# A change to a kernel

A Trainium2 kernel in raw Bass. Each change is traced through the code before it is run; then its result is given, and at the end why.

## The inputs

From the reference program:

~~~python
D_MODEL = 1024
BATCH = 1
SEQ = 512
DEPTH = 2
GRID_W = 64
CTX_LEN = 256
Q_BLOCK = 128
EPS = 1e-6
ROPE_BASE = 10000.0
H_A = 8
Q_LORA = 384
KV_LORA = 256
NOPE_A = 64
ROPE_A = 32
V_A = 64
H_B = 4
DH_B = 64
V_B = 2 * DH_B
D_FF = 2816
CONV_W = 3
QKV_B = H_B * 2 * DH_B
IN_W = Q_LORA + KV_LORA + ROPE_A + 3 * QKV_B + 2 * D_MODEL
A_HEADS = 8
HEAD_DIM = 64
A_WIDTH = A_HEADS * HEAD_DIM
IDX_HEADS = 4
IDX_DIM = 64
TOPK_MAX = 256
ATTN_SCALE = HEAD_DIM ** -0.5
IDX_SCALE = (IDX_DIM ** -0.5) * (IDX_HEADS ** -0.5)
ROPE_THETA = 500000.0
ROT_DIM = HEAD_DIM // 4
B_HEADS = 4
B_DK = 32
B_DV = 64
B_KWIDTH = B_HEADS * B_DK
B_VWIDTH = B_HEADS * B_DV
GATE_RANK = 16
GATE_TAU = 16.0
CHUNK = 64
POOL_WINDOWS = (2, 4, 8, 16)
C_GROUPS = 4
C_GROUP_DIM = 64
C_WIDTH = C_GROUPS * C_GROUP_DIM
MIX_WIDTH = A_WIDTH + B_VWIDTH + C_WIDTH
IN_WIDTH = sum(SPLIT_SIZES)
CONV_WIDTH = 3
_drawn_inputs = setup_inputs
def setup_inputs(seed=0):
    out = dict(first_inputs(seed))
    for name, value in second_inputs(seed + 1).items():
        if name != "x":
            out[name + "_2"] = value
    return out
def setup_inputs(seed=0):
    import zlib
    import numpy as np
    out = dict(_drawn_inputs(seed))
    spreads = {}
    factors = {'g_mix': 5.568,
     'g_ffn': 3.047,
     'g_q': 8.0,
     'g_kv': 8.0,
     'lam_q1': 4.593,
     'lam_k1': 4.801,
     'lam_q2': 4.577,
     'lam_k2': 5.167,
     'g_sub': 4.843,
     'conv_b': 4.653,
     'b_gate_2': 8.0,
     'gla_norm_g_2': 5.886,
     'norm2_g_2': 2.749,
     'conv_b_2': 6.677,
     'final_norm_g_2': 2.842}
    for name, (base, spread) in spreads.items():
        noise = np.random.default_rng([zlib.crc32(name.encode()), seed]).standard_normal(out[name].shape)
        drawn = base * np.exp(spread * noise) if base else spread * noise
        out[name] = __import__('jax').numpy.asarray(drawn.astype(out[name].dtype))
    for name, factor in factors.items():
        out[name] = (out[name] * factor).astype(out[name].dtype)
    return out
~~~

## The kernel

This version passes the check below. Parts that the changes do not touch are left out, as marked.

~~~python
import math
import numpy as np
import concourse.bass as bass
import concourse.mybir as mybir
from concourse.alu_op_type import AluOpType as ALU
P = 128
D = 1024
DC = D // P
CTX, SEQ = 256, 512
TOK = CTX + SEQ
LAYERS = 2
EPS = 1e-6
# ... lines 13 to 15 left out
H_B, DH_B = 4, 64
# ... lines 17 to 20 left out
MODS = 6 * DC
HEADS, HD = 8, 64
# ... lines 23 to 30 left out
HALVES = (256, 128, 64, 32, 16)
QT = SEQ // P
NORM_BANK = 7
TILE_COLS = P
SLAB_TILES = 8
SLAB = SLAB_TILES * TILE_COLS
RAW_SLOTS, SPLIT_SLOTS = 2, 2
# ... lines 38 to 47 left out
    at, n = {}, 0
# ... lines 49 to 58 left out
        at[name] = (n, width)
# ... lines 60 to 66 left out
HALF = FC // 2
BOTH_DOWN = HALF * DC // SLAB_TILES
# ... lines 69 to 75 left out
ADA_GROUPS = ([(0, m) for m in range(2 * DC)], [(0, m) for m in range(2 * DC, MODS)],
              [(1, m) for m in range(2 * DC, MODS)], [(1, m) for m in range(2 * DC)])
ADA_VECTORS = (2, 2, 1, 2)
ADA_SLOTS = (0, 2, 6, 8)
# ... lines 80 to 83 left out
ADA_AFTER = {**{n: 2 for n in range(2, 8)}, 8: 1, 9: 1, **{n: 2 for n in range(10, 15)}, 21: 5, 22: 3}
# ... lines 85 to 89 left out
    return sum(len(range(slot, len(tiles), slots)) for tiles, slots in zip(ADA_GROUPS[1:group], ADA_SLOTS[1:])
               if slot < slots)
class Count:
    def __init__(self, n=0):
        self.n, self.i, self.per = n, None, 0
    def add(self, k=1):
        self.n += k
        return self
    def now(self, back=0, times=1):
        v = (self.n - back) * times
        return v if self.i is None else self.i * (self.per * times) + v
    def enter(self, i, per):
        self.i, self.per, self.start = i, per, self.n
    def leave(self, turns):
        assert self.n == self.start + self.per, (self.n, self.start, self.per)
        self.i, self.n = None, self.start + self.per * turns
# ... lines 106 to 115 left out
        for c, _ in self.counts:
# ... lines 117 to 119 left out
BOTH = [(0, CTX), (CTX, SEQ)]
LAT = [(CTX, SEQ)]
def roped(tiles):
    events, pending = [], None
    for name, groups, rope in tiles:
        events += [("gemm", name, g) for g in groups]
        if pending is not None:
            events.append(("rot", pending, None))
        pending = name if rope else None
    if pending is not None:
        events.append(("rot", pending, None))
    return events
def tile_of(name, groups):
    return [("gemm", name, g) for g in groups]
def lora_events(l):
    G = groups_of(l)
    events = [e for m in range(3) for e in tile_of(("cq", m), G)]
# ... lines 137 to 143 left out
def up_events(l):
    G = groups_of(l)
    after = {("qr", 0): ("dq", 3), ("qr", 1): ("qr", 0), ("qn", 0): ("qr", 1)}
    events = []
# ... lines 148 to 160 left out
    for kind, name, g in units:
# ... lines 162 to 165 left out
    total, done, at = sum(w for w, _ in pieces), 0.0, 0
# ... lines 167 to 185 left out
    kind, m = name
    if kind in ("qr", "qn"):
# ... lines 188 to 191 left out
def plain(*names):
    return [("gemm", name, g) for name in names for g in LAT]
GATE_ROW, KEY_ROW = 32, 64
IN2_INDEX = (plain(("qi", 0), ("qi", 1), "kgw") + [("rot", ("qi", 0), None), ("rot", ("qi", 1), None)]
# ... lines 196 to 203 stand in the diff
          for l in range(LAYERS)]
POOL_SLABS = [range(n + 5, n + 20) for n in IN2_AT]
# ... lines 206 to 210 left out
def build(nc, wstream, ada_w, c_in, params, x_in, rope_tab, pos_in, cnt_in, ada_first, c_cols, out):
    from contextlib import ExitStack
    ctx = ExitStack()
    with ctx:
# ... lines 215 to 240 left out
        def ph(name, kb, shape, dt=F32):
            return sb(name, shape, dt, at=PH + int(kb * KB))
# ... lines 243 to 254 left out
        SEQS = (TOK, SEQ)
# ... lines 256 to 269 left out
        rot = [[ph(f"rot{l}{i}", a + 2 * i, [P, SEQ]) for i in range(2)] for l, a in enumerate((127, 135))]
# ... lines 271 to 293 left out
        h2 = ph("h2", 0, [P, 2, DC, SEQ], F32R)
# ... lines 295 to 307 left out
        qa = ph("qa", 32, [P, 4, SEQ])
        ka = ph("ka", 40, [P, 4, SEQ])
        va = ph("va", 48, [P, QT, 512])
# ... lines 311 to 315 left out
        rb = ph("rb", 70, [P, 2, SEQ])
# ... lines 317 to 325 left out
        cos2 = ph("cos2", 81, [P, SEQ])
        sin2 = ph("sin2", 83, [P, SEQ])
# ... lines 328 to 335 left out
        att_diag = [ph(f"att_diag{i}", a, [P, SEQ]) for i, a in enumerate((97, 125, 141, 127))]
        tmp = [ph(f"tmp{i}", 130 + 2 * i, [P, SEQ]) for i in range(4)]
        pos = ph("pos", 126, [P, SEQ], I32)
        win = [ph(f"win{i}", 138 + 4.125 * i, [P, 2, PAD + SEQ]) for i in range(2)]
        cnt = ph("cnt", 122, [P, 2, SEQ])
# ... lines 341 to 353 stand in the diff
            return par[rows, a + j:a + j + w]
        def banks(b, n):
            return ps[:, b:b + 2, :].rearrange("p b n -> p (b n)")[:, 0:n]
# ... lines 357 to 359 left out
        raw_ready = [sem(f"raw_ready{i}") for i in range(RAW_SLOTS)]
        hi_split = sem("hi_split")
        split_done = sem("split_done")
        slab_used = sem("slab_used")
# ... lines 364 to 367 left out
        ada_ready = [sem(f"ada_ready{i}") for i in range(max(ADA_SLOTS))]
# ... lines 369 to 375 left out
        acc_taken = sem("acc_taken")
# ... lines 377 to 383 left out
        full_ready = sem("full_ready")
        hi_ready = sem("hi_ready")
# ... lines 386 to 390 left out
        rot_done = sem("rot_done")
# ... lines 392 to 402 left out
        o_ready = sem("o_ready")
        o_taken = sem("o_taken")
# ... lines 405 to 431 left out
        def _(sp):
# ... lines 433 to 435 left out
            def reload(turn, s):
                sp.wait_ge(split_done, turn * RAW_SLOTS + (s + 1 - RAW_SLOTS))
# ... lines 438 to 442 left out
            def load_c(group):
                sp.wait_ge(ada_space, group)
                sp.dma_start(ada_c[group][:, :, :], c_in[:, 0:ADA_VECTORS[group], :]).then_inc(c_loaded, 16)
            def load_tile(group, n):
# ... lines 447 to 449 left out
                sp.dma_start(ada_t[group][n % slots][:, :], ada_w[first + n]).then_inc(ada_ready[n % slots], 16)
# ... lines 451 to 461 left out
            end = max(ADA_AFTER) + 3 + RAW_SLOTS - (max(ADA_AFTER) + 3) % RAW_SLOTS
# ... lines 463 to 470 left out
            for group, first in ((2, DOWN_AT[0]), (3, DOWN_AT[1])):
                load_turns(end // RAW_SLOTS, first // RAW_SLOTS)
                ahead, tiles, n = first + RAW_SLOTS, len(ADA_GROUPS[group]), 0
                end = -(-(ahead + BOTH_DOWN) // RAW_SLOTS) * RAW_SLOTS
                for g in range(first // RAW_SLOTS * RAW_SLOTS, end):
                    reload(g // RAW_SLOTS, g % RAW_SLOTS)
# ... lines 477 to 483 stand in the diff
                assert n == tiles
            load_turns(end // RAW_SLOTS, N_SLABS // RAW_SLOTS)
# ... lines 486 to 490 left out
        def _(pe):
            slab, res, sq, hl = Count(), Count(), Count(), Count()
            items, outs, norms, added = Count(), Count(), Count(), Count()
            def open_slab():
                slab.add()
                pe.wait_ge(split_done, slab.now())
                return split[:, (slab.n - 1) % SPLIT_SLOTS]
            owner = {}
            def open_acc(n, bank=None):
                res.add()
                if bank is not None:
                    if bank in owner:
                        pe.wait_ge(acc_taken, owner[bank])
                    owner[bank] = res.n
                    return ps[:, bank, 0:n]
                if res.n > ACC_BANKS or res.i is not None:
                    pe.wait_ge(acc_taken, res.now(back=ACC_BANKS))
                return ps[:, (res.n - 1) % ACC_BANKS, 0:n]
            def product(o, w, t, a, first, last):
                wh, wl = (w[:, j, t * P:(t + 1) * P] for j in range(2))
                nc.tensor.matmul(o, wh, a[0], start=first, stop=False)
                nc.tensor.matmul(o, wh, a[1], start=False, stop=False)
                return nc.tensor.matmul(o, wl, a[0], start=False, stop=last)
            def gemm(w, t0, K, act, g, closes, bank=None, signal=acc_ready):
                o = open_acc(g[1], bank)
                for k in range(K):
                    mm = product(o, w, t0 + k, act(k, g), k == 0, k == K - 1)
                if closes:
                    mm.then_inc(slab_used, 1)
                else:
                    mm.then_inc(signal, 1)
            def rotate(perm, src, after, bank=None):
                pe.wait_ge(acc_taken, after)
                o = open_acc(SEQ, bank)
                nc.tensor.matmul(o, col(perm, 0, P), src, start=True, stop=True).then_inc(acc_ready, 1)
            def norm(segs, sums, heads=1):
                tiles = norm_sums(segs, sums, heads)
                norm_spread(0, tiles, heads)
            def norm_sums(segs, sums, heads=1):
                norms.add()
                if norms.n > 1:
                    pe.wait_ge(var_ready, norms.now(back=1))
                weight = col("ones") if heads == 1 else col("headsum", 0, P)[:, 0:P:DV]
                tiles = [[c0 + t * P for c0, n in groups for t in range(n // P)] for _, groups in segs]
# ... lines 535 to 563 left out
            def own(t):
                return lambda k, g: (t[:, 0, k, 0:g[1]], t[:, 1, k, 0:g[1]])
# ... lines 566 to 661 left out
            def mla(l):
# ... lines 663 to 674 left out
                G = groups_of(l)
# ... lines 676 to 678 left out
                        placed["tiles"] = norm_sums([(3, own_tokens(l, G)), (2, BOTH)], sumL[l])
                    elif what == "spread":
                        norm_spread(0, placed["tiles"])
# ... lines 682 to 785 left out
                def fill(i, part):
                    for kind, name, g, k in fills[i][part]:
                        if kind == "rot":
                            rotate(perm(name), src(name), at[name], bank=NORM_BANK)
                            rots.add()
                            continue
                        if k == 0:
                            if name not in at:
                                at["w"] = open_slab()
                            at["o"] = open_acc(g[1], NORM_BANK)
                            at[name] = res.n
                        mm = product(at["o"], at["w"], k, cols(h_hl)(k, g), k == 0, k == DC - 1)
                        if k == DC - 1:
                            mm.then_inc(slab_used if closes_slab(name, g) else acc_ready, 1)
# ... lines 800 to 843 left out
            def wait_rot():
                pe.wait_ge(rot_done, rots.now())
# ... lines 846 to 860 left out
            def mixed(l):
                G = groups_of(l)
# ... lines 863 to 908 left out
            def chunk_norm(groups, sums, first=0):
                tiles = [(c0 - first) // P + t for c0, n in groups for t in range(n // P)]
# ... lines 911 to 961 left out
            def ffn_both():
                chunk_norm(BOTH, sumN[0])
                for half in range(2):
# ... lines 965 to 972 left out
                    for m in range(DC):
                        os = [open_acc(g[1]) for g in BOTH]
                        for k in range(HALF):
# ... lines 976 to 980 left out
                            for o, g in zip(os, BOTH):
                                mm = product(o, w, t % SLAB_TILES, wide(k, g), k == 0, k == HALF - 1)
                                if g == BOTH[-1] and t % SLAB_TILES == SLAB_TILES - 1:
                                    mm.then_inc(slab_used, 1)
# ... lines 985 to 990 left out
            def in2(l):
                src = {"qa": qa, "ka": ka, "qi": qi}
                def projections(events, at=None):
                    project(events, lambda name: (0, DC, True, True, LAT[-1]), lambda name: own(h2),
                            lambda name: "perm_2",
                            lambda name: ki[:, :] if name == "ki" else src[name[0]][:, name[1], :], layer=l, at=at)
# ... lines 997 to 1004 left out
            def index_logits(t, h):
# ... lines 1006 to 1008 left out
                pe.wait_ge(rot_done, rots.now() + INDEX_ROTS)
# ... lines 1010 to 1014 left out
            def gla(l):
                for c in range(2):
                    pe.wait_ge(pool_ready, l + 1)
                    o = open_acc(SEQ)
                    nc.tensor.matmul(o, col(f"w_pool{l}", c * P, P), tmp[c][:, :], start=True, stop=True).then_inc(acc_ready, 1)
                pe.wait_ge(acc_taken, res.now())
                pe.wait_ge(qk_ready, (l + 1) * 10)
                def products(p):
# ... lines 1023 to 1031 left out
                    for lev in (4, 2, 3):
                        half = HALVES[lev]
                        for j in range(QT):
                            for k0 in (0,) if lev != 3 else (0, 2 * half):
                                for h in heads:
                                    if lev == 4:
                                        mm = block_product(h, 2, j * P, lev, j * P, P, j * P, P)
                                    else:
# ... lines 1040 to 1051 stand in the diff
                        v = vb[:, j, h * DV:(h + 1) * DV]
                        mm = nc.tensor.matmul(o[:, j * P:(j + 1) * P], v, att_diag[h][:, j * P:(j + 1) * P],
                                              start=j == 0, stop=j == QT - 1)
                        if j < QT - 1:
                            at = (0, 4 * P, 3 * P)[j]
                            nc.tensor.matmul(o[:, (j + 1) * P:SEQ], v, att_off_t[h][:, at:at + (QT - 1 - j) * P],
# ... lines 1058 to 1069 stand in the diff
                        r = slice(HD * a, HD * a + HD)
                        mm = nc.tensor.matmul(ps[:, 2 * (i % 2) + a, 0:(t + 1) * P], qa[r, j, t * P:(t + 1) * P],
                                              ka[r, j, 0:(t + 1) * P], start=True, stop=True)
                    mm.then_inc(s_ready, 1)
                def turn_maps(i):
# ... lines 1075 to 1078 left out
                    for a in range(2):
                        for k in range(t + 1):
                            mm = nc.tensor.transpose(ps[:, 4 + a, k * P:(k + 1) * P], p2[i % 3][:, a, k * P:(k + 1) * P],
                                                     col("ident", 0, P))
                    mm.then_inc(t_ready, 1)
                def value(i):
                    j, t = STEPS_2[i]
                    pe.wait_ge(t_taken, items.now() + i + 1)
                    pe.wait_ge(o_taken, outs.now() + max(i - 1, 0))
# ... lines 1088 to 1106 stand in the diff
                normed.add(n)
                exped.add(2 * n)
                outs.add(n)
                maps.add(2 * n)
            def mixed2(l):
                pe.wait_ge(o_taken, outs.now())
                tiles = norm_sums([(1, [(0, SEQ)])] * 2, sumG, heads=2)
# ... lines 1114 to 1135 left out
        def _(act):
            res, acc, slab, sq, full = Count(), Count(), Count(), Count(), Count()
            norms, squared, rots, items, outs = (Count() for _ in range(5))
            merges, steps, idx, spreads = (Count() for _ in range(4))
            cut = Count()
            copy = ACT.Copy
            def take(n, closes, bank=None):
                res.add()
                if closes:
                    slab.add()
                    act.wait_ge(slab_used, slab.now())
                else:
                    acc.add()
                    act.wait_ge(acc_ready, acc.now())
                return ps[:, (res.n - 1) % ACC_BANKS if bank is None else bank, 0:n]
            def bring(dst, src, func=copy, closes=False, **kw):
                nc.scalar.activation(dst, src, func, **kw).then_inc(acc_taken, 1)
                if closes:
                    split_high()
            def split_high():
# ... lines 1156 to 1159 left out
                act.wait_ge(raw_ready[n % RAW_SLOTS], n // RAW_SLOTS * 16 + 16)
                if n >= SPLIT_SLOTS:
                    act.wait_ge(slab_used, n - SPLIT_SLOTS + 1)
                nc.scalar.activation(split[:, n % SPLIT_SLOTS, 0, :], raw[:, n % RAW_SLOTS, :], copy).then_inc(hi_split, 1)
            def pass_slab():
                slab.add()
                act.wait_ge(slab_used, slab.now())
# ... lines 1167 to 1171 left out
            def squares(src, chunks, groups, first, ring):
                act.wait_ge(acc_taken, res.now())
                c = span(groups)
                for k in range(chunks):
                    dst = first
                    if k:
                        squared.add()
                        dst = ring[squared.n % 2]
                        if squared.n > 2:
                            act.wait_ge(sq_summed, squared.now(back=2))
                    nc.scalar.activation(dst[:, c], src(k), ACT.Square).then_inc(sq_ready, 1)
# ... lines 1183 to 1187 left out
            def square_part(m, g, sums, ring, first=0):
                res.add()
                act.wait_ge(acc_taken, res.now())
                dst = sums
                if m:
                    squared.add()
                    dst = ring[squared.n % 2]
# ... lines 1195 to 1197 left out
            def raise_chunk(m, gains, double=False):
# ... lines 1199 to 1203 left out
                for i in range(2 if double else 1):
                    dst = sumR[i]
                    if m:
                        squared.add()
                        dst = sqR[squared.n % 2]
# ... lines 1209 to 1230 left out
            def span(groups):
                return slice(groups[0][0], groups[-1][0] + groups[-1][1])
# ... lines 1233 to 1267 left out
            def mla(l):
                G = groups_of(l)
# ... lines 1270 to 1330 left out
                def fill(i, part):
                    for kind, name, g, k in fills[i][part]:
                        if k == DC - 1:
                            settle(l, kind, name, g, bank=NORM_BANK)
# ... lines 1335 to 1372 left out
            def mixed(l):
                G = groups_of(l)
# ... lines 1375 to 1474 left out
            def ffn_both(l):
# ... lines 1476 to 1478 left out
                def tile(m, j):
                    full.add()
                    convs.add()
                    act.wait_ge(full_ready, full.now(back=2))
# ... lines 1483 to 1488 left out
                    act.wait_ge(full_ready, full.now())
                    nc.scalar.activation(gw_hl[:, 0, m, :], cbw[:, :], copy).then_inc(hi_ready, 1)
                for half in range(2):
# ... lines 1492 to 1494 left out
                    for m in range(DC):
# ... lines 1496 to 1498 left out
                        if half == 0:
                            res.add(len(BOTH))
                            if m == DC - 1:
                                pass_slab()
                                act.wait_ge(acc_taken, res.now())
# ... lines 1504 to 1509 left out
            def in2(l):
                act.dma_start(cnt[:, :, :], cnt_in).then_inc(rope_in, 16)
                dsts = {"qa": qa, "ka": ka, "qi": qi, "rb": rb}
                whole = {"qb": qb, "kb": kb}
                z, t = tmp[2][:, :], tmp[3][:, :]
                inv = lambda t: rstd[:, (QT if l == 0 else 0) + t:(QT if l == 0 else 0) + t + 1]
                def gemm(name):
                    o = take(SEQ, True)
                    if name == "kgw":
                        nc.scalar.activation(ki[KEY_ROW:P, :], o[KEY_ROW:P, :], copy)
                        nc.scalar.activation(ki[0:P - KEY_ROW, :], o[KEY_ROW:P, :], copy)
                        nc.scalar.activation(wi_rows[0:IDX_HEADS, :], o[0:IDX_HEADS, :], copy, scale=IDX_SCALE)
                        r = slice(GATE_ROW, GATE_ROW + GATE_RANK)
                        bring(wi_rows[r, :], o[r, :], closes=True)
                    elif isinstance(name, str):
                        bring(whole[name][:, :], o, closes=True)
                    elif name[0] == "uc":
                        bring(uc[:, name[1], PAD:], o, closes=True)
                    elif name[0] == "qa":
# ... lines 1529 to 1535 stand in the diff
                        elif kind == "gemm":
                            gemm(name)
                        elif kind == "turn":
                            o = take(QT * IDX_HEADS, False).rearrange("p (t h) -> p t h", h=IDX_HEADS)
                            for t in range(QT - 1):
                                nc.scalar.activation(wi[:, t, :], o[:, t, :], ACT.Identity, scale=inv(t))
                            bring(wi[:, QT - 1, :], o[:, QT - 1, :], ACT.Identity, scale=inv(QT - 1))
                        elif kind == "gate":
                            bring(z, take(SEQ, False), ACT.Identity, bias=col(f"b_gate{l}"))
                        else:
                            o = take(SEQ, False)
                            if j >= 2:
                                act.wait_ge(rot_done, rots.now() + j - 1)
# ... lines 1549 to 1557 stand in the diff
                    roots(QT, QT)
                projections(IN2_INDEX[1:2], 0)
                take_spread(*((rs_x, rs_in) if l == 0 else (rs_in,)))
                projections(IN2_INDEX[2:], 0)
                projections(IN2_PLAIN, INDEX_ROTS)
                act.wait_ge(acc_taken, res.now())
                step(nc.scalar.activation(t, z, ACT.Abs))
                pass_slab()
                step(nc.scalar.activation(t, t, ACT.Exp, scale=-1.0))
                pass_slab()
                nc.scalar.activation(t, t, ACT.Ln, bias=col("ones", 0)).then_inc(gate_ln, 1)
# ... lines 1569 to 1578 stand in the diff
                        nc.scalar.activation(buf[:, lev, :], buf[:, lev, :], ACT.Exp, scale=sign / GATE_TAU).then_inc(lev_e, 1)
            def index_relu(t, h):
                nk = (t + 1) * P
                idx.add()
                act.wait_ge(idx_ready, idx.now())
                if idx.n > 2 * IDX_HEADS:
                    act.wait_ge(score_step, idx.now() - 2 * IDX_HEADS)
# ... lines 1586 to 1595 stand in the diff
                    mix_high(k)
                for p in range(2):
                    pairs.add()
                    act.wait_ge(att_ready, pairs.now())
# ... lines 1600 to 1605 stand in the diff
                n = len(STEPS_2)
                def exps(i):
                    nk, st = (STEPS_2[i][1] + 1) * P, stat[:, i % 2, :]
                    for a in range(2):
                        act.wait_ge(s_max, maxed.now() + 2 * i + a + 1)
                        p = p2[i % 3][:, a, 0:nk]
                        nc.scalar.activation(p, p, ACT.Exp, bias=st[:, a:a + 1], scale=-1.0,
                                             accum_out=st[:, 2 + a:3 + a]).then_inc(p_ready, 1)
# ... lines 1614 to 1627 stand in the diff
                        exps(i + 2)
# ... lines 1629 to 1634 stand in the diff
            def mixed2(l):
                roots(2 * 2 * QT)
                for k in (4, 5):
                    full.add()
                    act.wait_ge(full_ready, full.now())
# ... lines 1640 to 1660 left out
        def _(dve):
            res, vs, sqs, norms, his, added, ada = (Count() for _ in range(7))
            outs, silus, merges = Count(), Count(), Count()
            idx, pairs, levels, measured, tables = Count(), Count(), Count(), Count(), Count()
            rots, spreads, scored, exped = (Count() for _ in range(4))
            cut = Count()
            def split_low(k=1):
# ... lines 1668 to 1687 left out
            def v(ins):
                vs.add()
                ins.then_inc(v_step, 1)
                dve.wait_ge(v_step, vs.now())
            def span(groups):
                return slice(groups[0][0], groups[-1][0] + groups[-1][1])
# ... lines 1694 to 1708 left out
            def reciprocal_roots(segs, heads=1):
# ... lines 1710 to 1712 left out
                for _, groups, n_feat in segs:
                    tiles = sum(n for _, n in groups) // P
# ... lines 1715 to 1731 left out
            def low(src, dst, shift=None):
                dve.wait_ge(hi_ready, his.add().now())
                if shift is None:
                    ins = nc.vector.tensor_tensor(dst[1], src, dst[0].bitcast(F32), ALU.subtract)
                else:
                    for c, value in shift:
                        ins = nc.vector.scalar_tensor_tensor(dst[1][:, c], src[:, c], value, dst[0][:, c].bitcast(F32),
                                                             ALU.add, ALU.subtract)
                ins.then_inc(hl_ready, 1)
# ... lines 1741 to 1874 left out
            def rope(dst, rotated, cos, sin):
                v(nc.vector.tensor_tensor(rotated, rotated, sin, ALU.mult))
                v(nc.vector.tensor_tensor(dst, dst, cos, ALU.mult))
                return nc.vector.tensor_tensor(dst, dst, rotated, ALU.add)
# ... lines 1879 to 1950 left out
                def fill(i):
                    for part in fills[i]:
                        for kind, name, g, k in part:
                            if k == DC - 1:
                                settle(l, kind, name, g)
# ... lines 1956 to 2000 left out
            def mixed(l):
                G = groups_of(l)
# ... lines 2003 to 2056 left out
                for m in range(DC):
                    for g in G:
                        closes = g == G[-1]
# ... lines 2060 to 2093 left out
            def take_scaled(dst, slab, factors):
                res.add()
                dve.wait_ge(slab_used, slab + 1)
                nc.vector.tensor_tensor(dst, ps[:, (res.n - 1) % ACC_BANKS, :], factors, ALU.mult).then_inc(acc_taken, 1)
                dve.wait_ge(acc_taken, res.now())
            def take_residual(m, g, gate, slab):
# ... lines 2100 to 2102 left out
                else:
                    dve.wait_ge(slab_used, slab + 1)
# ... lines 2105 to 2109 left out
                ins.then_inc(acc_taken, 1)
                dve.wait_ge(acc_taken, res.now())
# ... lines 2112 to 2139 left out
            def ffn_both(l):
# ... lines 2141 to 2143 left out
                def tile(m, j, chunk):
                    split_low()
                    res.add(2)
                    dve.wait_ge(acc_taken, res.now())
# ... lines 2148 to 2150 left out
                    dve.wait_ge(acc_taken, res.now())
# ... lines 2152 to 2154 left out
                    nc.vector.tensor_tensor(cbw[:, :], saw[:, :], cbw[:, :], ALU.mult).then_inc(full_ready, 1)
                    low(cbw[:, :], [gw_hl[:, p, chunk, :] for p in range(2)])
                for half in range(2):
# ... lines 2158 to 2162 left out
                    group, closed, done = 2 + half, 0, 0
                    free_place()
                    for m in range(DC):
                        for t in range(m * HALF, (m + 1) * HALF):
                            if t % SLAB_TILES == SLAB_TILES - 1 and t < DC * HALF - 1:
# ... lines 2168 to 2177 stand in the diff
                        for g in BOTH:
                            closes = m == DC - 1 and g == BOTH[-1]
                            take_residual(m, g, mod[:, l, 5 * DC + m, lat_col(g)],
                                          DOWN_AT[half] + BOTH_DOWN - 1 if closes else None)
# ... lines 2182 to 2207 left out
            def in2(l):
                dsts = {"qa": qa, "ka": ka, "qi": qi}
                def results(events, j, beside=None):
                    for kind, name, g in events:
# ... lines 2212 to 2216 left out
                        elif kind == "rot":
                            dve.wait_ge(acc_taken, res.now())
                            dst = ki[:, :] if name == "ki" else dsts[name[0]][:, name[1], :]
                            rope(dst, rot2[j % 2][:, :], cos2[:, :], sin2[:, :]).then_inc(rot_done, 1)
                            if beside is not None:
                                beside(j)
# ... lines 2223 to 2232 stand in the diff
                    second_roots()
                results(IN2_INDEX[1:2], 0)
# ... lines 2235 to 2237 left out
                nc.vector.tensor_tensor(cos2[:, :], cos_t[:, :], rs_in[:, :], ALU.mult).then_inc(tab_made, 1)
                nc.vector.tensor_tensor(sin2[:, :], sin_t[:, :], rs_in[:, :], ALU.mult).then_inc(tab_made, 1)
# ... lines 2240 to 2245 left out
                dve.wait_ge(acc_taken, res.now())
# ... lines 2247 to 2292 left out
            def distances(lev):
# ... lines 2294 to 2302 left out
                nc.vector.tensor_scalar(qd[:, lev, :], z, limit, None, ALU.min).then_inc(lev_d, 1)
                nc.vector.tensor_scalar(kd[:, lev, :], z, -limit, None, ALU.max).then_inc(lev_d, 1)
                measured.add(2)
            def decayed(lev):
                levels.add(2)
                dve.wait_ge(lev_e, levels.now())
                nc.vector.scalar_tensor_tensor(qd[:, lev, :], qb[:, :], DK ** -0.5, qd[:, lev, :], ALU.mult, ALU.mult)\
# ... lines 2310 to 2316 stand in the diff
                    mix_low(k)
                causal = col("gla_mask", 0, P).unsqueeze(1).to_broadcast([P, QT, P])
                blocks = lambda t: t.rearrange("p (j i) -> p j i", i=P)
                dve.wait_ge(rot_done, rots.now())
                for p in range(2):
                    pairs.add()
                    dve.wait_ge(att_ready, pairs.now())
                    for h in range(2):
# ... lines 2325 to 2330 stand in the diff
                    t = STEPS_2[i][1]
                    nk, st = (t + 1) * P, stat[:, i % 2, :]
# ... lines 2333 to 2343 left out
                        ins = nc.vector.tensor_scalar(p, p, st[:, 4 + a:5 + a], None, ALU.mult)
                    ins.then_inc(p_normed, 1)
# ... lines 2346 to 2358 stand in the diff
                        maxima(i + 2)
                    if i:
# ... lines 2361 to 2366 stand in the diff
                exped.add(2 * n)
                outs.add(n)
            def mixed2(l):
                segs = [(1, [(0, SEQ)], DV)] * 2
                add_squares(segs, sumG, None)
                reciprocal_roots(segs, heads=2)
                silus.add()
# ... lines 2374 to 2382 stand in the diff
                    take_residual(m, LAT[0], None, OUT2_AT[l] + m)
                    split_low()
                    raised_low(m, lambda m: col(f"norm2{l}", m), 1)
# ... lines 2386 to 2401 left out
        def _(pool):
            steps = Count()
            def v(ins):
                steps.add()
                ins.then_inc(g_step, 1)
                pool.wait_ge(g_step, steps.now())
            def split_low(n):
                pool.wait_ge(hi_split, n + 1)
                nc.gpsimd.tensor_tensor(split[:, n % SPLIT_SLOTS, 1, :], raw[:, n % RAW_SLOTS, :],
                                        split[:, n % SPLIT_SLOTS, 0, :].bitcast(F32), ALU.subtract).then_inc(split_done, 1)
            def window(g, width):
                last, to, back = uc if g == 0 else win[(g - 1) % 2], win[g % 2], width // 2
# ... lines 2414 to 2418 left out
            for l in range(LAYERS):
# ... lines 2420 to 2429 left out
                pool.wait_ge(acc_taken, result)
# ... lines 2431 to 2453 left out
                for n, t in enumerate((qb, kb)):
                    pool.wait_ge(acc_taken, result + n + 1)
# ... lines 2456 to 2537 left out
def weight_stream(a):
    stream = np.zeros((N_SLABS, P, SLAB_TILES, P), np.float32)
    at = [0]
    def slab(tiles):
        for j, t in enumerate(tiles):
            stream[at[0], :, j, 0:t.shape[1]] = t
        at[0] += 1
    def rows(w, cols):
        return [w[k * P:(k + 1) * P, cols] for k in range(w.shape[0] // P)]
    def span(c0, n=P):
        return slice(c0, c0 + n)
# ... lines 2549 to 2560 left out
    def ffn_halves(up, down):
        for half in range(2):
# ... lines 2563 to 2565 left out
            part = down[half * HALF * P:(half + 1) * HALF * P]
            tiles = [t for m in range(DC) for t in rows(part, span(m * P))]
# ... lines 2568 to 2585 left out
        slab([t for j in range(H_A // 2) for t in rows(kn, span(j * P))])
# ... lines 2587 to 2608 left out
    for l in range(LAYERS):
# ... lines 2610 to 2614 left out
        parts[:, span(GATE_ROW, GATE_RANK)] = w[:, span(2628, GATE_RANK)]
        parts[:, span(KEY_ROW, HD)] = w[:, span(1792, HD)]
        slab(rows(parts, span(0)))
        for c0 in (2644, 2772, 1860, 1988, 2372, 2500):
# ... lines 2619 to 2626 stand in the diff
    assert at[0] == USED_SLABS, (at[0], USED_SLABS)
    return stream.reshape(N_SLABS, P, SLAB)
# ... lines 2629 to 2662 left out
~~~

## The check

Each version is built for the chip and then run in the instruction-level simulator with its race detector on. The run must end, and the outputs must be finite and agree with the reference within bounds. A version can fail by a data race, a semaphore race, a deadlock, NaN or inf, wrong values, a read of memory that it has not written, or a refusal by the build. The simulator fills memory that was never written with NaN and refuses most reads of bytes that still belong to an earlier tile.

## Change 1, to the kernel above

~~~diff
--- before.py
+++ after.py
@@ -196,8 +196,19 @@
              + plain(("uc", 0)) + [("rot", "ki", None), ("turn", "wi", None)])
 IN2_PLAIN = (plain(("uc", 1)) + indexed(1) + plain("qb") + indexed(2) + plain("kb") + indexed(3)
              + plain(("rb", 0), ("rb", 1)) + [("gate", "z", None)])
-IN2_ROPED = roped([((name, m), LAT, True) for name in ("qa", "ka") for m in range(HEADS * HD // P)])
-INDEX_ROTS, IN2_ROTS = 3, 3 + 2 * HEADS * HD // P
+IN2_ROPED = roped([((name, m), LAT, True) for m in range(2) for name in ("qa", "ka")])
+INDEX_ROTS, IN2_ROTS = 3, 3 + 4
+LATE_PAIR, LAST_PAIR = 2, 3
+def late_pieces(i):
+    if i < 4:
+        return [[("gemm", ("qa", LAST_PAIR), 2 * i)], [("gemm", ("qa", LAST_PAIR), 2 * i + 1)]]
+    if i == 4:
+        return [[("rot", ("qa", LAST_PAIR), 0)], [("gemm", ("ka", LAST_PAIR), 0), ("gemm", ("ka", LAST_PAIR), 1)]]
+    if i < 8:
+        return [[("gemm", ("ka", LAST_PAIR), 2 * i - 8)], [("gemm", ("ka", LAST_PAIR), 2 * i - 7)]]
+    return [[("rot", ("ka", LAST_PAIR), 0)] if i == 8 else [], []]
+def late_ends(i):
+    return [(kind, name) for part in late_pieces(i) for kind, name, k in part if kind == "rot" or k == DC - 1]
 STEPS_2 = [(j, t) for j in range(HEADS // 2) for t in range(QT)]
 MIX_ORDER = (6, 7, 0, 1, 2, 3, 4, 5)
 IN2_AT = [LAYERS * (MIX_SLABS + OUT_SLABS) + BOTH_SLABS + FFN_SLABS + l * (IN2_SLABS + OUT_SLABS + FFN_SLABS)
@@ -341,13 +352,14 @@
         rot2 = [ph(f"rot2{i}", 126 + 2 * i, [P, SEQ]) for i in range(2)]
         gcum = ph("gcum", 94, [P, SEQ])
         ones2 = ph("ones2", 96, [P, SEQ])
-        mix = ph("mix", 0, [P, DC, SEQ])
+        mix = [ph(f"mix{k}", a, [P, SEQ]) for k, a in enumerate((134, 136, 134, 136, 130, 132, 143, 145))]
+        rot3 = [ph(f"rot3{i}", 56 + 2 * i, [P, SEQ]) for i in range(2)]
         sumG = [ph(f"sumG{i}", 94 + 2 * i, [P, SEQ]) for i in range(2)]
         unG = [ph(f"unG{i}", 98 + 2 * i, [P, SEQ]) for i in range(2)]
         p2 = [ph(f"p2{i}", 102 + 4 * i, [P, 2, SEQ]) for i in range(3)]
         pT2 = [ph(f"pT2{i}", 114 + 4 * i, [P, 2, SEQ]) for i in range(2)]
         top8 = ph("top8", 108, [P, 8])
-        mix_hl = [ph(f"mix_hl{k}", a, [P, 2, SEQ], F32R) for k, a in enumerate((78, 82, 122, 126, 56, 66, 62, 74))]
+        mix_hl = [ph(f"mix_hl{k}", a, [P, 2, SEQ], F32R) for k, a in enumerate((122, 142.5, 78, 82, 56, 66, 62, 74))]
         ps = ctx.enter_context(nc.psum_tensor("ps", [P, 8, BANK], F32))
         def col(name, j=0, w=1, rows=slice(0, P)):
             a, _ = COLS[name]
@@ -477,7 +489,7 @@
                     if g == ahead:
                         load_c(group)
                     if g >= ahead:
-                        upto = ADA_SLOTS[group] + tiles * max(g - ahead - RAW_SLOTS, 0) // (BOTH_DOWN - 3)
+                        upto = ADA_SLOTS[group] + tiles * max(g - ahead - RAW_SLOTS, 0) // (BOTH_DOWN - 4)
                         for _ in range(min(upto, tiles) - n):
                             load_tile(group, n)
                             n += 1
@@ -1040,12 +1052,17 @@
                                         mm = block_product(h, 2, j * P + k0 + half, lev, j * P + k0, half,
                                                            j * P + k0 + half, half, k0)
                     mm.then_inc(att_ready, 1)
+                whole = lambda k, g: own(h2)(k, (0, SEQ))
                 products(0)
+                gemm(open_slab(), 0, DC, whole, (0, SEQ), True, bank=6)
                 pe.wait_ge(att_off, pairs.now() + 1)
                 pe.wait_ge(att_masked, pairs.now() + 1)
                 products(1)
                 pairs.add(2)
+                rotate("perm_2", qa[:, LATE_PAIR, :], owner[6], bank=7)
+                gemm(open_slab(), 0, DC, whole, (0, SEQ), True, bank=6)
             def gla_values(p):
+                pe.wait_ge(acc_taken, owner[6 + p])
                 for j in range(QT):
                     for h in (2 * p, 2 * p + 1):
                         o = ps[DV * (h % 2):DV * (h % 2) + DV, 6 + p, :]
@@ -1058,12 +1075,26 @@
                                              start=False, stop=False)
                 mm.then_inc(o_ready, 1)
             def dsa(l):
-                wait_rot()
                 n = len(STEPS_2)
+                late = {"qa": qa, "ka": ka}
+                at = {}
                 pe.wait_ge(att_off, pairs.now())
                 pe.wait_ge(att_masked, pairs.now())
+                def fill(i, part):
+                    for kind, name, k in late_pieces(i)[part]:
+                        if kind == "rot":
+                            rotate("perm_2", late[name[0]][:, name[1], :], owner[7], bank=7)
+                            continue
+                        if k == 0:
+                            at["w"], at["o"] = open_slab(), open_acc(SEQ, 7)
+                        mm = product(at["o"], at["w"], k, own(h2)(k, (0, SEQ)), k == 0, k == DC - 1)
+                        if k == DC - 1:
+                            mm.then_inc(slab_used, 1)
                 def scores(i):
                     j, t = STEPS_2[i]
+                    if t == 0 and j != 1:
+                        rots.add(2 if j else 0)
+                        wait_rot()
                     if i >= 2:
                         pe.wait_ge(s_max, maps.now() + 2 * (i - 1))
                     for a in range(2):
@@ -1088,19 +1119,25 @@
                     for k in range(t + 1):
                         for a in range(2):
                             h = 2 * j + a
-                            mm = nc.tensor.matmul(ps[HD * a:HD * a + HD, 6 + i % 2, 0:P], va[:, k, h * HD:(h + 1) * HD],
+                            mm = nc.tensor.matmul(ps[HD * a:HD * a + HD, 6, P * (i % 2):P * (i % 2 + 1)],
+                                                  va[:, k, h * HD:(h + 1) * HD],
                                                   pT2[i % 2][:, a, k * P:(k + 1) * P], start=k == 0, stop=k == t)
                     mm.then_inc(o_ready, 1)
                 scores(0)
                 scores(1)
+                rotate("perm_2", ka[:, LATE_PAIR, :], owner[6], bank=7)
                 for p in range(2):
                     gla_values(p)
                 outs.add(2)
                 for i in range(n):
                     if i + 2 < n:
                         scores(i + 2)
+                    if i == 0:
+                        pe.wait_ge(o_taken, outs.now())
+                    fill(i, 0)
                     if i:
                         value(i - 1)
+                    fill(i, 1)
                     turn_maps(i)
                 value(n - 1)
                 items.add(n)
@@ -1529,7 +1566,8 @@
                         bring(qa[:, name[1], :], o, closes=True, scale=-HD ** -0.5)
                     else:
                         bring(dsts[name[0]][:, name[1], :], o, closes=True)
-                def projections(events, j, beside=None):
+                def projections(events, j, beside=()):
+                    beside = list(beside)
                     for kind, name, g in events:
                         if kind == "idx":
                             index_relu(*name)
@@ -1549,9 +1587,9 @@
                             else:
                                 act.wait_ge(tab_made, 2 * (l + 1))
                             bring(rot2[j % 2][:, :], o)
-                            if beside is not None:
-                                beside(j)
                             j += 1
+                        if beside:
+                            decays(*beside.pop(0))
                 projections(IN2_INDEX[:1], 0)
                 roots(QT)
                 if l == 0:
@@ -1569,10 +1607,10 @@
                 pass_slab()
                 token_major(QT, 512, 1, lambda t: va[:, t, :], inv)
                 token_major(QT, 256, 2, lambda t: vb[:, t, :], inv)
-                projections(IN2_ROPED, INDEX_ROTS, beside=lambda j: decays(j - INDEX_ROTS))
+                projections(IN2_ROPED, INDEX_ROTS, beside=((0, 1), (2,), (3,), (4,)))
                 rots.add(IN2_ROTS)
-            def decays(lev):
-                if 0 <= lev < len(HALVES):
+            def decays(*levs):
+                for lev in levs:
                     for buf, sign in ((qd, 1.0), (kd, -1.0)):
                         levels.add()
                         act.wait_ge(lev_d, levels.now())
@@ -1586,10 +1624,25 @@
                 nc.scalar.activation(relu[t % 2][h][:, 0:nk], ps[:, ACC_BANKS + h, 0:nk], ACT.Relu).then_inc(relu_ready, 1)
             pairs, levels = Count(), Count()
             def mix_high(k):
-                nc.scalar.activation(mix_hl[k][:, 0, :], mix[:, k, :], copy).then_inc(hi_ready, 1)
+                nc.scalar.activation(mix_hl[k][:, 0, :], mix[k][:, :], copy).then_inc(hi_ready, 1)
+            def late_tile(name):
+                kind, j = name
+                bank = 6 if j == LATE_PAIR else 7
+                o = take(SEQ, True, bank)
+                if kind == "qa":
+                    bring(qa[:, j, :], o, closes=True, scale=-HD ** -0.5)
+                else:
+                    bring(ka[:, j, :], o, closes=True)
+            def late_rot():
+                o, k = take(SEQ, False, 7), lates.n
+                lates.add()
+                if k % 4 >= 2:
+                    act.wait_ge(rot_done, rots.now() + k % 4 - 1)
+                bring(rot3[k % 2][:, :], o)
+            lates = Count()
             def gla(l):
                 for c in range(2):
-                    bring(mix[:, 6 + c, :], take(SEQ, False), ACT.Identity, scale=col(f"pool_scale{l}", c))
+                    bring(mix[6 + c][:, :], take(SEQ, False), ACT.Identity, scale=col(f"pool_scale{l}", c))
                 act.wait_ge(acc_taken, res.now())
                 act.wait_ge(qk_ready, (l + 1) * 10)
                 for k in (6, 7):
@@ -1600,6 +1653,10 @@
                     for h in range(2):
                         ins = nc.scalar.activation(att_off_t[2 * p + h][:, :], banks(3 * h, 6 * P), copy)
                     ins.then_inc(att_off, 1)
+                    if p == 0:
+                        late_tile(("qa", LATE_PAIR))
+                late_rot()
+                late_tile(("ka", LATE_PAIR))
                 act.wait_ge(rb_scaled, l + 1)
                 nc.scalar.activation(rb[:, :, :], rb[:, :, :], ACT.Silu).then_inc(silu_done, 1)
             def dsa(l):
@@ -1614,14 +1671,17 @@
                 def high(j):
                     act.wait_ge(o_taken, outs.now() + QT * (j + 1))
                     mix_high(j)
+                late_rot()
                 exps(0)
                 exps(1)
                 for p in range(2):
                     outs.add()
                     act.wait_ge(o_taken, outs.now())
-                    squares(lambda _: mix[:, 4 + p, :], 1, [(0, SEQ)], sumG[p], None)
+                    squares(lambda _: mix[4 + p][:, :], 1, [(0, SEQ)], sumG[p], None)
                 for i in range(n):
                     nk = (STEPS_2[i][1] + 1) * P
+                    for kind, name in late_ends(i):
+                        late_rot() if kind == "rot" else late_tile(name)
                     act.wait_ge(t_ready, items.now() + i + 1)
                     nc.scalar.activation(pT2[i % 2][:, :, 0:nk], ps[:, 4:6, 0:nk], copy).then_inc(t_taken, 1)
                     if i + 2 < n:
@@ -1629,6 +1689,7 @@
                     if i and i % QT == 0:
                         high(i // QT - 1)
                 high(n // QT - 1)
+                rots.add(4)
                 items.add(n)
                 maxed.add(2 * n)
                 outs.add(n)
@@ -2168,10 +2229,10 @@
                                 split_low()
                                 if closed == 1:
                                     dve.wait_ge(c_ready, group + 1)
-                                end = min(len(ADA_GROUPS[group]) * closed // (BOTH_DOWN - 3), len(ADA_GROUPS[group]))
+                                end = min(len(ADA_GROUPS[group]) * closed // (BOTH_DOWN - 4), len(ADA_GROUPS[group]))
                                 ada_tiles(group, done, end - done)
                                 closed, done = closed + 1, end
-                                if closed == BOTH_DOWN - 2:
+                                if closed == BOTH_DOWN - 3:
                                     add_bias(group)
                                     if half:
                                         gains_of(l + 1, 0)
@@ -2223,10 +2284,10 @@
                             j += 1
                 def gate_beside(j):
                     n = j - INDEX_ROTS
-                    if n == 1:
+                    if n == 0:
                         dve.wait_ge(qk_scaled, 2 * (l + 1))
-                    if 0 <= n - 1 < len(HALVES):
-                        decayed(n - 1)
+                        decayed(0)
+                    decayed(n + 1)
                 reciprocal_roots([(DC, [(0, SEQ)], D)])
                 results(IN2_INDEX[:1], 0)
                 if l == 0:
@@ -2310,7 +2371,7 @@
                     .then_inc(qk_ready, 1)
                 nc.vector.tensor_tensor(kd[:, lev, :], kb[:, :], kd[:, lev, :], ALU.mult).then_inc(qk_ready, 1)
             def mix_low(k):
-                low(mix[:, k, :], (mix_hl[k][:, 0, :], mix_hl[k][:, 1, :]))
+                low(mix[k][:, :], (mix_hl[k][:, 0, :], mix_hl[k][:, 1, :]))
             def gla(l):
                 res.add(2)
                 for k in (6, 7):
@@ -2325,6 +2386,20 @@
                         ins = nc.vector.tensor_tensor(blocks(att_diag[2 * p + h][:, :]), blocks(ps[:, 3 * h + 2, :]), causal,
                                                       ALU.mult)
                     ins.then_inc(att_masked, 1)
+                    res.add()
+                    split_low()
+                    if p == 0:
+                        res.add()
+                    else:
+                        late_rope(("qa", LATE_PAIR), res.now(back=1))
+            def late_rope(name, taken):
+                kind, j = name
+                dst, k = (qa if kind == "qa" else ka)[:, j, :], lates.n
+                lates.add()
+                dve.wait_ge(acc_taken, taken)
+                rope(dst, rot3[k % 2][:, :], cos2[:, :], sin2[:, :]).then_inc(rot_done, 1)
+                rots.add()
+            lates = Count()
             def dsa(l):
                 n = len(STEPS_2)
                 def maxima(i):
@@ -2346,13 +2421,14 @@
                 def out_tile(i):
                     j, t = STEPS_2[i]
                     dve.wait_ge(o_ready, outs.now() + i + 1)
-                    nc.vector.tensor_copy(mix[:, j, t * P:(t + 1) * P], ps[:, 6 + i % 2, 0:P]).then_inc(o_taken, 1)
+                    nc.vector.tensor_copy(mix[j][:, t * P:(t + 1) * P], ps[:, 6, P * (i % 2):P * (i % 2 + 1)])\
+                        .then_inc(o_taken, 1)
                 maxima(0)
                 maxima(1)
                 for p in range(2):
                     outs.add()
                     dve.wait_ge(o_ready, outs.now())
-                    nc.vector.tensor_copy(mix[:, 4 + p, :], ps[:, 6 + p, :]).then_inc(o_taken, 1)
+                    nc.vector.tensor_copy(mix[4 + p][:, :], ps[:, 6 + p, :]).then_inc(o_taken, 1)
                 for i in range(n):
                     normalise(i)
                     if i + 2 < n:
@@ -2361,6 +2437,15 @@
                         out_tile(i - 1)
                         if i % QT == 0:
                             mix_low(i // QT - 1)
+                    if i == 0:
+                        res.add()
+                        late_rope(("ka", LATE_PAIR), res.now())
+                    for kind, name in late_ends(i):
+                        res.add()
+                        if kind == "rot":
+                            late_rope(name, res.now())
+                        else:
+                            split_low()
                 out_tile(n - 1)
                 mix_low(n // QT - 1)
                 scored.add(n)
@@ -2374,9 +2459,9 @@
                 dve.wait_ge(silu_done, silus.now())
                 wait_spread()
                 for k in range(2):
-                    v(nc.vector.scalar_tensor_tensor(unG[k][:, :], mix[:, 4 + k, :], col(f"gla_g{l}", k),
+                    v(nc.vector.scalar_tensor_tensor(unG[k][:, :], mix[4 + k][:, :], col(f"gla_g{l}", k),
                                                      spread(ACC_BANKS, k * QT, SEQ), ALU.mult, ALU.mult))
-                    nc.vector.tensor_tensor(mix[:, 4 + k, :], unG[k][:, :], rb[:, k, :], ALU.mult).then_inc(full_ready, 1)
+                    nc.vector.tensor_tensor(mix[4 + k][:, :], unG[k][:, :], rb[:, k, :], ALU.mult).then_inc(full_ready, 1)
                 for k in (4, 5):
                     mix_low(k)
                 for m in range(DC):
@@ -2619,8 +2704,9 @@
             slab(rows(w, span(c0)))
         by_k(w, 1024, 512, 4)
         by_k(w, 2116, 256, 2)
-        for m in range(8):
+        for m in range(HEADS * HD // P):
             slab(rows(w, span(m * P)))
+            slab(rows(w, span(HEADS * HD + m * P)))
         for m in range(DC):
             slab(rows(a["w_out_2"][l], span(m * P)))
         ffn(a["w_up_2"][l], a["w_down_2"][l])
~~~

### Trace

1. The diff, in order.
- The schedule halves `IN2_ROPED` to pairs 0 and 1, sets `IN2_ROTS` to 7, and adds `late_pieces` and `late_ends`.
- Layout: `mix` leaves KiB 0 for eight 2 KiB tiles, `rot3` goes at 56 and 58, and `mix_hl` is permuted.
- `BOTH_DOWN - 3` becomes `- 4` on SP and in the Vector code, and `- 2` becomes `- 3`.
- PE `gla` adds gemms into bank 6 and a rotation into bank 7.
- PE `dsa` adds a second rotation, `fill` into bank 7 and new `rot_done` waits. `value` moves to bank 6, column halves.
- ACT `projections`/`decays` regroup the levels. `late_tile` and `late_rot` are added, and `rots.add(4)` is new.
- DVE changes `gate_beside`, adds `late_rope` and extra `split_low` calls, and `out_tile` reads bank 6.
- Host: q and k slabs alternate.

2. Slab order. The host now emits q0,k0,q1,k1,q2,k2,q3,k3. PE opens slabs for qa0,ka0,qa1,ka1 in `IN2_ROPED`, qa2 and ka2 in `gla`, then qa3 at i=0 and ka3 at i=4. The orders agree. Each late slab has one `slab_used`, one ACT `closes=True` and one DVE `split_low()`. The Pool/DVE division inside `split_low` is left out.

3. Ada counts. With FC=22 (from `D_FF`), HALF=11 and BOTH_DOWN=11. DVE now computes `tiles*closed//7`. At closed=7 it reaches all tiles, closed becomes 8, and `closed == BOTH_DOWN - 3` is 8, so the bias follows the last tile. SP uses the same divisor and merely asks for tiles sooner. The count is consistent.

4. Decays. ACT takes levels 0,1, then 2, 3, 4 after the first four events. DVE runs `decayed(0)`, `decayed(1)` at n=0 and then 2, 3, 4 at n=1..3. Both reach five levels, ten `lev_e`, and `qk_ready` still gains 10 a layer. ACT runs ahead of DVE, and `decayed` waits `lev_e`. The callers of `distances` are left out.

5. Does the moved `mix` trample live data? h2 is 2*8*2 KiB = KiB 0..32 and is now needed through i=7, which is why `mix` leaves it. Tiles 0 and 2 share 134. `out_tile(8)` runs on DVE after `mix_low(0)`, and `low` waits `hi_ready`, so ACT's read of tile 0 is also behind it. Tiles 1 and 3 close likewise. `mix_hl[1]` at 142.5..146.5 covers `mix[6]` and parts of `mix[7]` and `att_diag[2]`. Tiles 6 and 7 are split in `gla`, and `high(1)` waits `o_taken` past the gla copies. That closes too.

6. `mix_hl[2]` (78..82) and `mix_hl[3]` (82..86) lie over `cos2` (81..83) and `sin2` (83..85), which late ropes still read. The last rope is DVE's at i=8. `high(2)` needs `o_taken` of tile 11, which DVE issues at i=12. The old order of indices would have met the ropes; this one does not. What held 56..60 before `rot3` is in lines left out, as are the `att_off_t` addresses.

7. Late rotations: four per layer. `late_rot` with k%4=2 waits `rots+1`, meaning rope 0 has finished with `rot3[0]`; k%4=3 waits `rots+2`. DVE increments `rot_done` once per rope. PE's `scores(8)`, issued at i=6, adds 2 and needs the ropes of qa2 (gla) and ka2 (DVE i=0). `scores(12)`, issued at i=10, needs the ropes DVE does at i=4 and i=8. All come earlier, so no cycle appears.

8. Result counts in DVE: p=0 adds two (qa2 and its rotation), p=1 adds one (ka2), and `late_rope` waits `back=1`, the rotation. PE opens gemm, rotate, gemm in that order. It matches.

9. Banks 6 and 7 between gla and dsa. `gla_values(p)` waits `acc_taken, owner[6 + p]`: bank 6 is owned by ka2, bank 7 by ka2's rotation. The fill at i=0 first waits `o_taken, outs.now()`, so both gla copies are done. Bank 7 later passes from gemm to rotation to gemm through `open_acc(SEQ, 7)`, which waits the previous owner. Sound.

10. Bank 6 inside the value loop. Previously value i went to bank `6 + i % 2`. Now it writes `ps[HD * a:HD * a + HD, 6, P * (i % 2):P * (i % 2 + 1)]`, and DVE reads `ps[:, 6, P * (i % 2):P * (i % 2 + 1)]`. The wait stays `pe.wait_ge(o_taken, outs.now() + max(i - 1, 0))`. For value(5) that is 4 tiles taken, 0..3. Tile 4's read is not covered. The columns differ (128..255 written, 0..127 read), but the bank and all four quadrants are the same.

11. Does some other wait order `out_tile(4)` before `value(5)`? PE at i=6 runs `scores(8)`, `fill(6,0)`, then `value(5)`.
- `scores(8)` waits `s_max` 14, so `maxima(6)`, in DVE iteration 4. Its `wait_rot` needs only ropes from gla and i=0.
- `fill(6,0)` carries k=4 of ka3 and opens nothing.
- `value(5)` waits `t_taken` for 5: ACT's copy, `turn_maps(5)`, and thus DVE `normalise(5)`.
- DVE iteration 5 is `normalise(5)`, `maxima(7)`, then `out_tile(4)`. The read is issued after everything PE has waited for.

ACT's `t_taken` chain at i=5 does not include `high`, which runs only when `i % QT == 0`. So nothing orders DVE's read of tile 4 against PE's write of tile 5.

12. Is that allowed? The Trainium skill's PSUM page says a TensorE write and a VectorE access to one bank and quadrant at once raise `PSUM_COLLISION`, disjoint columns included, and that semaphores must guard the bank, not the address. The old two banks satisfied the i-1 wait; one bank does not. `value(1)` already shows it: its wait is `outs+0` while `out_tile(0)` may be reading.

13. Would the start flag also spoil values? `start=k == 0` clears bits over bank 6 for 64 partitions. The earlier tile's group is finished, and data is not cleared, so tile i-1 remains readable. The two heads occupy different quadrants. No wrong sum comes from this.

14. Weighing. The counts, slab order, buffer reuse and late ropes close on printed lines, apart from the omitted lines. The one fault found is the unordered PE write and DVE read in PSUM bank 6, present from value(1) in every layer's `dsa`. It is schedule-dependent on the chip, but a detector that goes by ordering and bank should report it. The forecast is a data race, a PSUM bank conflict; the main doubt is whether disjoint columns count for the detector.

Verdict before the run: it fails with a data race (chance of passing: 27 in 100).

### Result

The version failed with a data race.

~~~text
PsumBankConflict: PSUM bank conflict (core 0): PE WRITE(ps) and the earlier DVE READ(ps) both use PSUM bank 6, partitions 0-31, and nothing orders them: the earlier instruction is DVE instruction #2138 and engine PE is only synchronized with DVE instructions through #2133.
Prior Instruction I-23296 : DVE TensorCopy wait:S[o_ready]>=83 out=[dt.float32@mix0_292_set:[[512, 128], [1, 128]]] in=[dt.float32@ps_set+3072:[[4096, 128], [1, 128]]]  update:S[o_taken]++1
Current Instruction I-11095 :  PE Matmult wait:S[o_taken]>=82 out=[dt.float32@ps_set+3200:[[4096, 64], [1, 128]]] in=[dt.float32@pT21_310_set:[[1024, 128], [1, 128]], dt.float32@va_237_set:[[2048, 128], [1, 64]]] start_tensor_calc=True stop_tensor_calc=False tile_size=(128, 64) tile_position=(0, 0) 
~~~

## Trying a fix

Steps 10 to 12 found this fault. The message's write at `ps_set+3200`, waiting `o_taken>=82`, is `value(1)`; the read at `ps_set+3072`, waiting `o_ready>=83`, is `out_tile(0)`. With one bank for all tiles, `value(i)` has to wait for tile i-1's copy.

~~~diff
--- before.py
+++ after.py
@@ -1116,5 +1116,5 @@
                     j, t = STEPS_2[i]
                     pe.wait_ge(t_taken, items.now() + i + 1)
-                    pe.wait_ge(o_taken, outs.now() + max(i - 1, 0))
+                    pe.wait_ge(o_taken, outs.now() + i)
                     for k in range(t + 1):
                         for a in range(2):
~~~

`value(i)` now follows `out_tile(i - 1)`, so no read of bank 6 is open when PE writes it. The new risk is a cycle. DVE issues that copy in iteration i, behind `normalise(i)` and `maxima(i + 2)`; these need PE work up to turn i, while `value(i)` comes at turn i+1. The late ropes and `mix_low` before it also rest on earlier PE work. The remaining doubt is a later fault in dsa or mixed2. Chance of passing: 86 in 100.

The patched version passed the check.

The run confirms that `outs.now() + i` orders PE's writes to bank 6 behind the previous tile's copy and that no deadlock follows; the patched version was not run on a chip. The patch cures the fault: the order was really missing. It gives up the overlap of `value(i)` with `out_tile(i - 1)` and keeps the rest of the change. No printed line shows another place to mend. The forecast that no cycle arises rested in part on the waits inside `maxima` and `normalise`, which are on left-out lines; the run bears it out.

## Why change 1 failed

The rule that decides the case is the one step 12 takes from the PSUM page of the Trainium skill: the guard goes by bank and quadrant. By that page an overlap on a chip raises `PSUM_COLLISION` and mostly spoils the read. Before the change, `6 + i % 2` gave neighbouring tiles different banks, so a wait up to tile i-2 covered the bank's last user.

The trace in hindsight. The forecast was right. Steps 10 to 12 decided it; step 12 named the very pair reported, and step 11's conclusion on `value(5)` holds. One remark there is false: ACT's `t_taken` chain at i=5 does include `high(0)`, which ACT runs at the end of iteration 4, before its own copy for i=5. `high(0)` waits only for tiles 0 to 3, so it does not order tile 4's read. Step 1 is false in "`mix_hl` is permuted": the offset 126 is dropped and 142.5 is new. Step 5 nevertheless uses 142.5. The result settles step 14's doubt: disjoint columns do count for the detector. Step 6 left the tenants of 56..60 and the `att_off_t` addresses open, though one tenant, `mix_hl[4]` at 56, is printed. Steps 2 and 4 left open the Pool/DVE division inside `split_low` and the callers of `distances`. The rest is on left-out lines; the patched version passes with them unchanged. The runs showed no second fault.

To carry over. Accesses by two engines to one PSUM bank and quadrant need an order between them, whatever columns they use. When a change moves tiles from separate banks into one bank on the same quadrants, recount the waits: the producer's wait, or some other chain, must put its write behind the read of the tile that used the bank just before, or, where the columns differ, that read behind its write.
